# A change to a kernel

A Trainium2 kernel in Tile. Each change is traced through the code before it is run; then its result is given, and at the end why.

## The inputs

From the reference program:

~~~python
D_MODEL = 1024
BATCH = 1
SEQ = 512
DEPTH = 1
DEC_BATCH = 1
DEC_SEQ = 2048
PAST_LEN = 128
N_HEADS = 8
QK_NOPE = 64
QK_ROPE = 32
V_DIM = 64
Q_RANK = 256
KV_RANK = 128
ATTN_W = N_HEADS * V_DIM
Q_BLOCK = 128
ROPE_THETA = 10000.0
SSM_W = D_MODEL // 2
SSM_GROUP = 16
SSM_GROUPS = SSM_W // SSM_GROUP
SSM_STATE = 64
N_DIR = 2
DT_MIN = 1e-3
DT_MAX = 1e-1
IN_W = Q_RANK + KV_RANK + QK_ROPE + SSM_W
MIX_W = ATTN_W + SSM_W
D_FF = 4 * D_MODEL
EPS = 1e-6
kernel_name = "hymba_s5_mla_encoder"
_first_inputs = setup_inputs
_narrow_inputs = setup_inputs
~~~

The reference program's inputs, by name, type and shape:

~~~text
x_prompt: float32 [1, 512, 1024]
x_sample: float32 [1, 2048, 1024]
norm1_g: float32 [1, 1024]
w_in: float32 [1, 1024, 928]
q_norm_g: float32 [1, 256]
w_uq: float32 [1, 256, 768]
kv_norm_g: float32 [1, 128]
w_ukv: float32 [1, 128, 1024]
lam_re: float32 [1, 2, 32, 64]
lam_im: float32 [1, 2, 32, 64]
log_dt: float32 [1, 2, 32]
b_re: float32 [1, 2, 32, 64, 16]
b_im: float32 [1, 2, 32, 64, 16]
c_re: float32 [1, 2, 32, 16, 64]
c_im: float32 [1, 2, 32, 16, 64]
d_skip: float32 [1, 512]
w_glu: float32 [1, 512, 512]
b_glu: float32 [1, 512]
attn_out_g: float32 [1, 512]
ssm_out_g: float32 [1, 512]
w_out: float32 [1, 1024, 1024]
norm2_g: float32 [1, 1024]
w_mlp1: float32 [1, 1024, 4096]
w_mlp2: float32 [1, 4096, 1024]
final_g: float32 [1024]
~~~

## The kernel

This version passes the check below. Parts that the changes do not touch are left out, as marked.

~~~python
from contextlib import ExitStack
import numpy as np
import concourse.bass as bass
import concourse.tile as tile
from concourse import mybir
F32 = mybir.dt.float32
F32R = mybir.dt.float32r
AF = mybir.ActivationFunctionType
ALU = mybir.AluOpType
AX = mybir.AxisListType
PSUM = bass.MemoryType.PSUM
D = 1024
TP, TS = 512, 2048
T = TP + TS
NB = T // 512
H = 8
G = 32
EPS = 1e-6
SCALE = 1.0 / float(np.sqrt(96.0))
NJ = 322
FF = 4096
NG = 2
ENG = mybir.EngineType
ATT_COST = 1.2
PRE_COST = 1.28
WAIT = 7
DVE_SUM = (2, 4)
POOL_X = ()
GLU_AT = 20
GLU_LAG = 0.0
QB = 1
SPARE = True
PT = 2
MX = 3
HB = 10
SSM_COST = 6.5
V_AT = 6
UR = 3
QR = 2
E_STT = False
N2, N3 = 10, 6
K_AT = 2
S0, S1 = 5, 30
PREP_AT = 11.0
GLU_COST = 2.6
R_COST = 5.2
Q_COST = 1.0
FX, FU, FM = True, True, True
X_POOL = False
QK_COST = 0.87
ES = 16
EW = [w for w in (8, 16, 32, 64, 128, 256) if w >= ES]
SLOT = 0.5
SSM_P = 9.8
QKV = [("k", 0), ("q", 4), ("v", 0), ("q", 5), ("k", 1), ("v", 1), ("q", 0), ("k", 2), ("v", 2), ("q", 1),
       ("k", 3), ("v", 3), ("q", 2), ("q", 3)]
UH = 10
QO = 2
QP = 3
CX = 4
CB = 1
A1_COST = 5.2
DEC_SB = True
SPY = 1
MANUAL = (ENG.PE, ENG.Activation, ENG.DVE, ENG.Pool, ENG.SP)
def order(n):
    return np.arange(n).reshape(n // 8, 8).T.reshape(-1)
def result(gen):
    while True:
        try:
            next(gen)
        except StopIteration as e:
            return e.value
def paced(state):
    while state:
        s = min(state, key=lambda s: s[:2])
        try:
            r = next(s[2])
        except StopIteration:
            state.remove(s)
            continue
        s[0] += r
        yield r
class Later:
    def __init__(self):
        self.due = []
    def __bool__(self):
        return bool(self.due)
    def add(self, n, f):
        while len(self.due) < n:
            self.due.append([])
        self.due[n - 1].append(f)
    def step(self):
        for f in self.due.pop(0) if self.due else ():
            f()
class Weights:
    DMA, HI, LO = 6, 4, 3
    def __init__(self, build, pool, raw_pool, srcs):
        self.build, self.pool, self.raw_pool, self.srcs = build, pool, raw_pool, srcs
        self.raw, self.tiles = {}, {}
        self.n = [0, 0, 0]
        self.clock = self.used = 0
    def load(self, upto):
        while self.n[0] < min(upto, len(self.srcs)):
            raw = self.raw_pool.tile([128, 4, 128], F32, tag="wr", name="wr")
            self.build.dma(raw, self.srcs[self.n[0]][0])
            self.raw[self.n[0]] = raw
            self.n[0] += 1
    def cast(self, upto):
        while self.n[1] < min(upto, len(self.srcs)):
            i = self.n[1]
            self.load(i + 1)
            wh = self.pool.tile([128, 4, 128], F32R, tag="wh", name="wh")
            wl = self.pool.tile([128, 4, 128], F32R, tag="wl", name="wl")
            self.build.hi(wh, self.raw[i])
            self.tiles[i] = (wh, wl)
            self.n[1] += 1
    def rest(self, upto):
        while self.n[2] < min(upto, len(self.srcs)):
            i = self.n[2]
            self.cast(i + 1)
            wh, wl = self.tiles[i]
            self.build.lo(wl, self.raw.pop(i), wh, self.srcs[i][1])
            self.n[2] += 1
    def tick(self):
        c = self.clock
        if c % 1 == 0:
            self.rest(int(c) + self.LO)
        else:
            self.cast(int(c) + self.HI)
            self.load(int(c) + self.DMA)
        self.clock += 0.5
    def take(self):
        self.rest(self.used + 1)
        self.used += 1
        return self.tiles.pop(self.used - 1)
class Build:
    def __init__(self, tc, ins, outs):
        self.tc, self.nc, self.i, self.o = tc, tc.nc, ins, outs
        self.spare = None
    def dma(self, out, in_):
        self.nc.sync.dma_start(out=out, in_=in_)
    def hi(self, out, in_, **kw):
        self.nc.scalar.activation(out, in_, AF.Copy, **kw)
    def lo(self, out, in_, hi, eng=None):
        (eng or self.nc.vector).tensor_tensor(out, in_, hi.bitcast(F32), ALU.subtract)
    def mm3(self, ps, wh, wl, xh, xl, start=True, stop=True):
        mm = self.nc.tensor.matmul
        mm(ps, wh, xh, start=start, stop=False)
        mm(ps, wh, xl, start=False, stop=False)
        mm(ps, wl, xh, start=False, stop=stop)
    def pool(self, es, side, name, bufs, psum=False):
        kw = {"space": PSUM} if psum else {}
        return es.enter_context(self.tc.tile_pool(name=name, bufs=bufs, side=side, **kw))
    def constants(self, pool):
        nc = self.nc
        self.ones = pool.tile([128, 128], F32, name="ones")
        nc.vector.memset(self.ones, 1.0)
        self.ident = pool.tile([128, 128], F32, name="ident")
        self.dma(self.ident, self.i["ident"])
        self.mhalf = pool.tile([128, 1], F32, name="mhalf")
        nc.vector.memset(self.mhalf, -0.5)
        self.gains = pool.tile([128, 36], F32, name="gains")
# ... lines 164 to 168 left out
    def rstd(self, sq, dim, ps_pool, sp, ptag, keep=None, by=None):
        nc = self.nc
        n = sq.shape[-1] // 128
        st = ps_pool.tile([128, n], F32, tag=ptag, name="stat")
        for j in range(n):
            nc.tensor.matmul(st[:, j:j + 1], sq[:, 128 * j:128 * j + 128], self.ones[:, 0:1], start=True, stop=True)
        c = sp.tile([128, n], F32, tag="stcol", name="stcol") if keep is None else keep
# ... lines 176 to 187 left out
        r = ps_pool.tile([128, 128 * n], F32, tag=ptag, name="rstd")
# ... lines 189 to 192 left out
    def load_w(self, pool, raw_pool, name, nk, cols, step, gains=None, between=None):
        wh = pool.tile([128, nk, cols], F32R, name=name + "h")
        wl = pool.tile([128, nk, cols], F32R, name=name + "l")
        for k in range(0, nk, step):
            raw = raw_pool.tile([128, step, cols], F32, tag="wraw", name="wraw")
# ... lines 198 to 210 left out
    def ssum(self, x, n, sp, tag):
        nc = self.nc
        w = x.shape[-1]
        sq = sp.tile([128, n, w], F32, tag=tag, name=tag)
        for k in range(n):
            nc.scalar.activation(sq[:, k], x[:, k], AF.Square)
        m = n
        while m > 1:
            m //= 2
            nc.gpsimd.tensor_tensor(sq[:, 0:m], sq[:, 0:m], sq[:, m:2 * m], ALU.add)
        return sq[:, 0]
    def project_u(self, es):
        nc = self.nc
        S = "right"
        wp = self.pool(es, S, "uw", 1)
# ... lines 226 to 233 left out
        def split_x(k):
            h_ = xp.tile([128, 512], F32R, tag="xh", name="xh")
            l_ = xp.tile([128, 512], F32R, tag="xl", name="xl")
            self.hi(h_, x[:, k])
            self.lo(l_, x[:, k], h_)
            xh.append(h_)
            xl.append(l_)
        def first_x(k):
            self.dma(x[:, k], self.i["xT"][:, k, 0:512])
            split_x(k)
        x = xr.tile([128, 8, 512], F32, tag="x", name="x")
        wh, wl = self.load_w(wp, rp, "w_u", 8, 512, 1, self.g1, first_x)
        yield 0.0
        for b in range(NB):
            if b:
                x = xr.tile([128, 8, 512], F32, tag="x", name="x")
# ... lines 250 to 254 left out
            acc = sp.tile([128, 512], F32, tag="acc", name="acc", bufs=2)
            add = nc.vector if b in DVE_SUM else nc.gpsimd
            for k in range(8):
                sq = acc if k == 0 else sp.tile([128, 512], F32, tag="sq", name="sq", bufs=4)
# ... lines 259 to 262 left out
            rs = sp.tile([128, 512], F32, tag="rs", name="rs", bufs=2)
            nc.scalar.activation(rs, r, AF.Copy)
            self.dma(self.rs1[b:b + 1], rs[0:1])
            for ms in ((0, 1), (2, 3)):
                todo = [(m, pm.tile([128, 512], F32, tag="mm", name="mm")) for m in ms]
# ... lines 268 to 271 left out
                for m, ps in todo:
                    o = op.tile([128, 512], F32, tag="o", name="o")
# ... lines 274 to 276 left out
    def store_u(self, m, t0, o):
        n = o.shape[1]
        if t0 < TP:
            d, j = self.uT[m][:, t0 // 64:(t0 + n) // 64, 0:64], 64
        else:
            d, j = self.uT[m][:, (t0 - TP) // 256:(t0 - TP + n) // 256, 64:320], 256
        self.dma(d, o.rearrange("p (t j) -> p t j", j=j))
    def project_qkv(self, es):
        nc = self.nc
        S = "right"
        wp = self.pool(es, S, "qw", 1)
# ... lines 288 to 291 left out
        with ExitStack() as es_c:
# ... lines 293 to 299 left out
            def load_x(n):
                if n < 2 * NB:
                    xs[n] = []
                    for k in range(0, 8, 2):
                        x = xr.tile([128, 2, 256], F32, tag="x", name="x")
                        self.dma(x, self.i["xT"][:, k:k + 2, 256 * n:256 * n + 256])
                        xs[n] += [x[:, 0], x[:, 1]]
            def latents(b):
                later = Later()
                rs = cp.tile([128, 512], F32, tag="rs", name="rs")
                self.dma(rs, self.rs1[b:b + 1].to_broadcast([128, 512]))
                for n in (2 * b, 2 * b + 1):
                    t0 = 256 * (n % 2)
                    x, xh, xl = xs.pop(n), [], []
                    for k in range(8):
                        h_ = xp.tile([128, 256], F32R, tag="xh", name="xh")
                        l_ = xp.tile([128, 256], F32R, tag="xl", name="xl")
# ... lines 317 to 324 left out
                    for m in (2, 0, 1, 3):
                        mm = 64 if m == 3 else 128
                        ps = pm.tile([128, 512], F32, tag="mm", name="mm")[0:mm, 0:256]
# ... lines 328 to 333 left out
                        if n == 2 * b:
# ... lines 335 to 338 left out
                            c[b][m] = sp.tile([128, 512], F32, tag=f"c{m}", name=f"c{m}", bufs=2 if m == 3 else 1)
                        def out(m=m, mm=mm, ps=ps, t0=t0):
                            d = c[b][m][0:mm, t0:t0 + 256]
                            if m < 3:
                                self.hi(d, ps)
                            else:
                                nc.vector.tensor_tensor(d, ps, rs[0:mm, t0:t0 + 256], ALU.mult)
                        later.add(1, out)
                while later:
                    later.step()
                    yield 0.4
            load_x(0)
# ... lines 351 to 356 left out
    def qkv(self, b, c, normed, sp, op, pm, weights):
        nc = self.nc
        V, S, GP = nc.vector, nc.scalar, nc.gpsimd
        kvh, kvl, uqh, uql = weights
        cols = lambda m: slice(m * 128, (m + 1) * 128)
        later = Later()
        c = c.pop(b)
        def step(cost):
            later.step()
            return cost
        tok = slice(b * 512, (b + 1) * 512)
        cq_t = sp.tile([128, 512], F32, tag="cos", name="cos")
        sn_t = sp.tile([128, 512], F32, tag="sin", name="sin")
        sk_t = sp.tile([64, 512], F32, tag="sik", name="sik")
# ... lines 371 to 373 left out
        tmp = lambda n: sp.tile([128, 512], F32, tag=f"r{n}", name=f"r{n}")
# ... lines 375 to 380 left out
        for n, (ks, gains, dim) in enumerate((((2,), self.gkv, 128), ((0, 1), self.gq, 256))):
# ... lines 382 to 389 left out
            for j, k in enumerate(ks):
                ch = sp.tile([128, 512], F32R, tag=f"ch{k}", name=f"ch{k}")
                cl = sp.tile([128, 512], F32R, tag=f"cl{k}", name=f"cl{k}")
                V.scalar_tensor_tensor(c[k], c[k], gains[:, j:j + 1], r, ALU.mult, ALU.mult)
                split[k] = ch, cl
                later.add(1, lambda ch=ch, k=k: self.hi(ch, c[k]))
                later.add(2, lambda cl=cl, ch=ch, k=k: self.lo(cl, c[k], ch))
                yield step(0.8)
        for _ in range(3):
            yield step(0.6)
        normed[0] = b
        (ckh, ckl), cq = split[2], [split[0], split[1]]
        turn = [0]
        def put(ps, tile_, h_, l_, view, store):
            turn[0] += 1
            if turn[0] % PT:
                later.add(1, lambda: self.hi(h_, view(ps)))
                later.add(2, lambda: self.lo(l_, view(ps), h_))
            else:
                o = op.tile([128, 512], F32, tag="ev", name="ev")
                later.add(1, lambda: S.activation(o, ps, AF.Copy))
                later.add(1, lambda: self.hi(h_, view(o)))
                later.add(2, lambda: self.lo(l_, view(o), h_, GP))
            later.add(4, lambda: store(tile_.bitcast(F32)))
        def put_rows(ps, store, n=128):
            o = op.tile([n, 2, 512], F32R, tag="qk", name="qk")
            put(ps, o, o[:, 0], o[:, 1], lambda x: x, store)
        kr = c[3]
        t1, t2 = tmp(0)[0:32], tmp(1)[0:32]
        ko = op.tile([32, 2, 512], F32R, tag="ro", name="kro", bufs=1)
        V.tensor_tensor(t1, kr[0:32], cq_t[0:32], ALU.mult)
        V.tensor_tensor(t2, kr[32:64], sk_t[32:64], ALU.mult)
        V.tensor_tensor(t1, t1, t2, ALU.add)
        later.add(1, lambda: self.hi(ko[:, 0], t1))
        later.add(2, lambda: self.lo(ko[:, 1], t1, ko[:, 0]))
        later.add(4, lambda: self.dma(self.Kr[b], ko.bitcast(F32)))
        yield step(1.2)
        rp_ = []
        for kind, m in QKV:
            ps = pm.tile([128, 512], F32, tag="mm", name="mm")
            if kind == "k":
                self.mm3(ps, kvh[:, 0, cols(m)], kvl[:, 0, cols(m)], ckh, ckl)
                put_rows(ps, lambda o, m=m: self.dma(self.Ks[b][2 * m:2 * m + 2], o))
            elif kind == "v":
                tt = slice(m * 128, (m + 1) * 128)
                self.mm3(ps, ckh[:, tt], ckl[:, tt], kvh[:, 0, 512:], kvl[:, 0, 512:])
                vo = op.tile([128, 4, 4, 64], F32R, tag="qk", name="vo")
                put(ps, vo, vo[:, :, 1:3], vo[:, :, 0:4:3],
                    lambda x: x.rearrange("p (a e d) -> p a e d", a=4, e=2),
                    lambda o, m=m: self.dma(self.Vs[b][m], o.rearrange("p a (e s) d -> p (a e) (s d)", e=2)))
            else:
                for k in range(2):
                    self.mm3(ps, uqh[:, k, cols(m)], uql[:, k, cols(m)], *cq[k], k == 0, k == 1)
                if m < 4:
                    put_rows(ps, lambda o, m=m: self.dma(self.Qs[b][2 * m:2 * m + 2, 0:64], o))
                else:
                    c_, s_ = tmp(2 * m - 8), tmp(2 * m - 7)
                    later.add(1, lambda c_=c_, ps=ps: V.tensor_tensor(c_, ps, cq_t, ALU.mult))
                    later.add(1, lambda s_=s_, ps=ps: V.tensor_tensor(s_, ps, sn_t, ALU.mult))
                    rp_.append((c_, s_))
                    if m == 5:
                        (c1, s1), (c2, s2) = rp_
                        later.add(2, lambda: GP.tensor_tensor(c1, c1, s2, ALU.subtract))
                        later.add(2, lambda: GP.tensor_tensor(c2, c2, s1, ALU.add))
                        def rope(r_, x):
                            o = op.tile([128, 2, 512], F32R, tag="ro", name="qr", bufs=1)
                            self.hi(o[:, 0], x)
                            later.add(1, lambda: self.lo(o[:, 1], x, o[:, 0], GP))
                            later.add(3, lambda: self.dma(self.Qs[b][:, 64 + 16 * r_:80 + 16 * r_], o.bitcast(F32)))
                        later.add(4, lambda: rope(0, c1))
                        later.add(8, lambda: rope(1, c2))
            yield step(1.1)
            yield step(1.1)
        while later:
            yield step(0.8)
    def cmul(self, outr, outi, ar, ai, br, bi, t, engs, conj=False):
        e1, e2 = engs
        t1, t2 = t
        e1.tensor_tensor(t1, ar, br, ALU.mult)
        e2.tensor_tensor(t2, ai, bi, ALU.mult)
        e1.tensor_tensor(outr, t1, t2, ALU.add if conj else ALU.subtract)
        e2.tensor_tensor(t1, ai, br, ALU.mult)
        e1.tensor_tensor(t2, ar, bi, ALU.mult)
        e2.tensor_tensor(outi, t1, t2, ALU.subtract if conj else ALU.add)
    def ssm_prep(self, kp, tp):
        nc = self.nc
        V, S = nc.vector, nc.scalar
        def t32(name, pool=tp, n=32):
            return pool.tile([128, n], F32, name=name)
        par = tp.tile([128, 3, 32], F32, name="par")
# ... lines 480 to 491 left out
        c1 = 6.28125
        c2 = float(np.float32(np.round((2 * np.pi - c1) * 2 ** 21) / 2 ** 21))
# ... lines 494 to 500 left out
        S.activation(cs, r, AF.Sin, scale=0.5)
        V.tensor_tensor(cs, cs, cs, ALU.mult)
        V.tensor_scalar(cs, cs, -2.0, 1.0, ALU.mult, ALU.add)
        P = tp.tile([128, 2, 32, 9], F32, name="P")
        tm = tp.tile([128, 2, 32, 16], F32, name="tm")
# ... lines 506 to 517 left out
        e8 = tp.tile([128, 2, 32], F32, name="e8")
# ... lines 519 to 527 left out
        self.r8 = kp.tile([128, 32], F32, name="r8")
# ... lines 529 to 531 left out
        self.pin = kp.tile([128, 2, 32, 8], F32, name="pin")
        pw = tp.tile([128, 2, 32, 8], F32, name="pw")
# ... lines 534 to 537 left out
        self.pout = kp.tile([128, 2, 32, 8], F32, name="pout")
# ... lines 539 to 548 left out
        bf = tp.tile([128, 2, 32], F32, name="bf")
# ... lines 550 to 552 left out
        B = tp.tile([128, 2, 32, 16], F32, name="B")
        self.dma(B, self.i["Bm"])
        self.bb = kp.tile([128, 2, 32, 16], F32, name="bb")
# ... lines 556 to 558 left out
        C = tp.tile([128, 2, 32, 16], F32, name="C")
        self.dma(C, self.i["Cm"])
        self.Cz = kp.tile([128, 2, 32, 2, 16], F32, name="Cz")
# ... lines 562 to 566 left out
        self.Dc = kp.tile([128, 32], F32, name="Dc")
        self.dma(self.Dc, self.i["Dm"])
        self.mask = kp.tile([128, NJ], F32, name="mask")
        self.dma(self.mask, self.i["mask"])
        self.Es = kp.tile([128, 2, 32, ES], F32, name="Es")
        self.Ek = kp.tile([128, len(EW), 3, 32], F32, name="Ek")
        E, te = self.Es, tp.tile([128, 2, 32, 16], F32, name="te")
        st_ = tp.tile([128, 2, 32], F32, name="step")
# ... lines 575 to 579 left out
        while w < 512:
# ... lines 581 to 588 left out
            t1, nx = t32("sqe"), tp.tile([128, 2, 32], F32, tag="nx", name="nx")
# ... lines 590 to 596 left out
    def ssm(self, es):
        tc, nc = self.tc, self.nc
        V, S, GP, PE = nc.vector, nc.scalar, nc.gpsimd, nc.tensor
        L = "left"
        bp = self.pool(es, L, "sb", 1)
        wp = self.pool(es, L, "sw", 2)
        gp = self.pool(es, L, "sg", 2)
        ps_y = self.pool(es, L, "spy", 1, True)
        Ub = [bp.tile([128, NJ], F32, name=f"U{n}") for n in range(2)]
        for u in Ub:
            V.memset(u[:, 64:65], 0.0)
            V.memset(u[:, 321:322], 0.0)
        def prep(gb):
            gs = slice(NG * gb, NG * gb + NG)
            shp = [128, NG, 8, 16]
            bh = lambda x: x.unsqueeze(3).to_broadcast(shp)
            bt = lambda x: x.unsqueeze(2).to_broadcast(shp)
            flat = lambda x: x.rearrange("p c g t h -> p c g (t h)")
            t = {}
            def products(key, pool, tab, mat, sub, add):
                ar, ai = bh(tab[:, 0, gs]), bh(tab[:, 1, gs])
                br, bi = bt(mat[0]), bt(mat[1])
                def first():
                    t[key] = pool.tile([128, 2, NG, 8, 16], F32, tag=key, name=key)
                    t["tm"] = bp.tile([128, 2, NG, 8, 16], F32, tag="tm", name="tm")
                    GP.tensor_tensor(t["tm"][:, 0], ar, br, ALU.mult)
                return [first,
                        lambda: GP.tensor_tensor(t["tm"][:, 1], ai, bi, ALU.mult),
                        lambda: GP.tensor_tensor(t[key][:, 0], t["tm"][:, 0], t["tm"][:, 1], sub),
                        lambda: GP.tensor_tensor(t["tm"][:, 0], ai, br, ALU.mult),
                        lambda: GP.tensor_tensor(t["tm"][:, 1], ar, bi, ALU.mult),
                        lambda: GP.tensor_tensor(t[key][:, 1], t["tm"][:, 0], t["tm"][:, 1], add)]
            def skip():
                t["dd"] = bp.tile([128, NG, 16], F32, tag="dd", name="dd")
                V.tensor_tensor(t["dd"], self.ident[:, 0:16].unsqueeze(1).to_broadcast([128, NG, 16]),
                                self.Dc[:, gs].unsqueeze(2).to_broadcast([128, NG, 16]), ALU.mult)
                C = t["C"]
                GP.tensor_tensor(C, self.Cz[:, :, gs, 0], self.Cz[:, :, gs, 1], ALU.add)
            def kernel_rows():
                Mf = flat(t["M"])
                t["kw"] = kw = ps_y.tile([128, NG, 2, 16], F32, tag="y", name="kw")
                for g in range(NG):
                    gg = NG * gb + g
                    z = kw[0:16, g, 1]
                    PE.matmul(kw[:, g], Mf[:, 0, g], self.Cz[:, 0, gg], start=True, stop=False)
                    for c in range(2):
                        PE.matmul(z, Mf[:, c, g, 112:128], self.Cz[:, c, gg, 0], start=False, stop=False)
                    PE.matmul(z, self.ident[:, 0:16], t["dd"][:, g], start=False, stop=False)
                    PE.matmul(kw[:, g], Mf[:, 1, g], self.Cz[:, 1, gg], start=False, stop=True)
            def rows_out():
                t["ws"] = bp.tile([128, NG, 2, 16], F32, tag="ws", name="ws")
                V.tensor_copy(t["ws"], t["kw"])
            W = self.Wd[gb]
            def store():
                for g in range(NG):
                    st0 = W[g].rearrange("k r h -> r k h")
                    self.dma(st0[7:15], t["ws"][:, g, 1])
                    self.dma(st0[0:7], t["ws"][0:112, g, 0])
            def spread():
                t["T"] = wp.tile([128, NG, 128], F32, tag="T", name="T")
                for g in range(NG):
                    src = bass.AP(tensor=W.tensor, offset=W.offset + g * 3840, ap=[[16, 8], [240, 16], [1, 128]])
                    self.dma(t["T"][:, g], src)
            def turn():
                t["tr"] = ps_y.tile([128, 2, NG, 128], F32, tag="y", name="tr")
                for c in range(2):
                    for g in range(NG):
                        PE.transpose(t["tr"][:, c, g], flat(t["M"])[:, c, g], self.ident)
            def turned():
                t["Mt"] = wp.tile([128, 2, NG, 128], F32, tag="Mt", name="Mt")
                self.hi(t["Mt"], t["tr"])
            t["C"] = C = bp.tile([128, 2, NG, 16], F32, tag=f"C{gb % 2}", name="C")
            m = products("M", bp, self.pin, (self.bb[:, 0, gs], self.bb[:, 1, gs]), ALU.subtract, ALU.add)
            o = products("O", wp, self.pout, (C[:, 0], C[:, 1]), ALU.subtract, ALU.add)
            stages = [(-5 + n, f) for n, f in enumerate(m)] + [(1.5, skip)]
            stages += [(4, kernel_rows), (6, rows_out), (8, store), (12, spread), (14, turn), (16, turned)]
            stages += [(2.5 + 1.2 * n, f) for n, f in enumerate(o)]
            return t, sorted(stages, key=lambda s: s[0])
        def group(gg, t):
            g = gg % NG
            m_, g8 = gg // 8, gg % 8
            U = Ub[gg % 2]
            s = {}
            def load():
                src = self.uT[m_][16 * g8:16 * g8 + 16].rearrange("h t j -> t h j")
                self.dma(U[:, 0:64], src[:, :, 0:64])
                self.dma(U[:, 65:321], src[:, :, 64:320])
            def start():
                s["E"] = gp.tile([128, 3, NJ], F32, tag="E", name="E")
                S.activation(s["E"][:, 0:2, 0:ES], self.Es[:, :, gg], AF.Copy)
            def scaled(n):
                w = EW[n]
                k = min(w, NJ - w)
                E = s["E"]
                er, ei, en = (self.Ek[:, n, c, gg:gg + 1] for c in range(3))
                s["te"] = te = bp.tile([128, 2, 2, 128], F32, tag="te", name="te")
                S.activation(te[:, 1, 0, 0:k], E[:, 1, 0:k], AF.Copy, scale=en)
                S.activation(te[:, 1, 1, 0:k], E[:, 0, 0:k], AF.Copy, scale=ei)
                S.activation(te[:, 0, :, 0:k], E[:, 0:2, 0:k], AF.Copy, scale=er)
            def doubled(n):
                w = EW[n]
                k = min(w, NJ - w)
                GP.tensor_tensor(s["E"][:, 0:2, w:w + k], s["te"][:, 0, :, 0:k], s["te"][:, 1, :, 0:k], ALU.add)
            def rest():
                S.activation(s["E"][:, 2], s["E"][:, 1], AF.Copy, scale=-1.0)
            def decay():
                s["dec"] = gp.tile([128, NJ], F32, tag="dec", name="dec")
                S.activation(s["dec"], self.mask, AF.Copy, scale=self.r8[:, gg:gg + 1])
            def inner():
                s["S"] = ps_s.tile([128, 2, 512], F32, tag="S", name="S")
                for c in range(2):
                    PE.matmul(s["S"][:, c, 0:NJ], t["Mt"][:, c, g], U, start=True, stop=True)
            def rotate():
                s["r1"] = r1 = gp.tile([128, 2, NJ], F32, tag="r1", name="r1")
                Sv, E = s["S"][:, :, 0:NJ], s["E"]
                V.tensor_tensor(r1, Sv, E[:, 0:1].to_broadcast([128, 2, NJ]), ALU.mult)
                V.tensor_tensor(Sv, Sv, E[:, 2:0:-1], ALU.mult)
                V.tensor_tensor(r1, Sv[:, ::-1], r1, ALU.add)
            def scan(back):
                dec = s["dec"]
                rf, Yf = s["r1"].rearrange("p c j -> p (c j)"), s["S"].rearrange("p c j -> p (c j)")
                if not back:
                    V.memset(Yf[:, 1:2 * NJ + 1:2 * NJ - 1], 0.0)
                for c in (1, 0) if back else (0, 1):
                    f_, e_ = slice(c * NJ, c * NJ + NJ), c * NJ + NJ
                    if back:
                        b_ = slice(e_ - 1, c * NJ - 1 if c else None, -1)
                        V.tensor_tensor_scan(Yf[64:128, b_], dec[64:128, ::-1], rf[64:128, b_], 0.0, ALU.mult, ALU.add)
                    else:
                        V.tensor_tensor_scan(Yf[0:64, 2 + c * NJ:2 + e_], dec[0:64], rf[0:64, f_], 0.0,
                                             ALU.mult, ALU.add)
            def unrotate():
                Yv = s["S"].rearrange("p c j -> p (c j)")[:, 1:2 * NJ + 1].rearrange("p (c j) -> p c j", c=2)
                E, x = s["E"], s["r1"]
                V.tensor_tensor(x, Yv, E[:, 0:1].to_broadcast([128, 2, NJ]), ALU.mult)
                V.tensor_tensor(Yv, Yv, E[:, 1:3], ALU.mult)
                V.tensor_tensor(x[:, ::-1], Yv, x[:, ::-1], ALU.add)
            def outer():
                O, x = flat(t["O"]), s["r1"]
                s["y"] = yp = ps_y.tile([128, NJ], F32, tag="y", name="yp")
                PE.matmul(yp, t["T"][:, g], U, start=True, stop=False)
                for c in range(2):
                    PE.matmul(yp, O[:, 1 - c, g], x[:, 1 - c], start=False, stop=c == 1)
            def gelu():
                s["ge"] = gp.tile([128, NJ], F32, tag="ge", name="ge")
                S.activation(s["ge"], s["y"], AF.Gelu_apprx_tanh)
            def store():
                self.dma(self.gT[m_][16 * g8:16 * g8 + 16].rearrange("h t j -> t h j"), s["ge"])
            flat = lambda x: x.rearrange("p c g t h -> p c g (t h)")
            stages = [(-8, load), (-10, start)]
            step = 9.0 / len(EW)
            for n in range(len(EW)):
                stages += [(-9.5 + step * n, lambda n=n: scaled(n)), (-9.5 + step * (n + 0.6), lambda n=n: doubled(n))]
            stages += [(-0.4, rest), (-3.2, decay), (0, inner), (2, rotate), (4.5, lambda: scan(False)),
                       (5.5, lambda: scan(True)), (6.5, unrotate), (9, outer), (11, gelu), (13, store)]
            return stages
        mats = {}
        mats[0], first = prep(0)
        for _, f in first:
            f()
        yield "manual"
        ps_s = self.pool(es, L, "sps", 2, True)
        events = []
        for gb in range(1, G // NG):
            mats[gb], stages = prep(gb)
            events += [(20 * gb - 10 + s, 1, gb, f) for s, f in stages]
        for gg in range(G):
# ... lines 764 to 770 left out
    def load_glu(self, k):
        self.dma(self.w_raw, self.i["w_glu"][:, k])
        self.hi(self.w_glu[0][:, k], self.w_raw)
        self.lo(self.w_glu[1][:, k], self.w_raw, self.w_glu[0][:, k])
    def glu(self, es, wp):
        nc = self.nc
        L = "left"
# ... lines 778 to 781 left out
        bg = wp.tile([128, 4], F32, name="bg")
        self.dma(bg, self.i["b_glu"])
        nc.vector.tensor_scalar(bg, bg, 0.5, None, ALU.mult)
        later = Later()
        g, gh, gl = {}, {}, {}
        def load(b):
            g[b] = gp.tile([128, 4, 512], F32, tag="g", name="g", bufs=3)
            gv = g[b].rearrange("p m (t j) -> p m t j", j=(64 if b == 0 else 256))
            for m in range(4):
                if b == 0:
                    self.dma(gv[:, m], self.gT[m, :, ::-1, 0:64])
                else:
                    self.dma(gv[:, m], self.gT[m, :, 9 - 2 * b:7 - 2 * b if b < 4 else None:-1, 65:321])
        def split(b, k):
            if k == 0:
                gh[b] = gp.tile([128, 4, 512], F32R, tag="gh", name="gh")
                gl[b] = gp.tile([128, 4, 512], F32R, tag="gl", name="gl")
            self.hi(gh[b][:, k], g[b][:, k])
            later.add(1, lambda: self.lo(gl[b][:, k], g[b][:, k], gh[b][:, k]))
# ... lines 801 to 810 left out
        for b in range(NB):
            for m in range(4):
                c = slice(128 * m, 128 * m + 128)
                ps = pm.tile([128, 512], F32, tag="mm", name="mm")
# ... lines 815 to 819 left out
                th = op.tile([128, 512], F32, tag="th", name="th")
                so = op.tile([128, 512], F32, tag="so", name="so")
                def gate(m=m, th=th, so=so, b=b):
                    nc.vector.scalar_tensor_tensor(so, th, 1.0, g[b][:, m], ALU.add, ALU.mult)
# ... lines 824 to 834 left out
    def attention(self, es):
        tc, nc = self.tc, self.nc
        V, S, GP, PE = nc.vector, nc.scalar, nc.gpsimd, nc.tensor
        R = "right"
# ... lines 839 to 845 left out
        Vt = [cp.tile([128, 16, 3, 64], F32R, name=f"V{n}") for n in range(2)]
        Kt = [cp.tile([97, 4, 2, 512], F32R, name=f"K{n}") for n in range(2)]
        onesel = cp.tile([128, 2, 128], F32, name="onesel")
# ... lines 849 to 855 left out
        def load_q(job, pool=qp):
            q = pool.tile([97, 2, 2, 512], F32R, tag="q", name="q")
            (h, b, _, n), (h2, b2, _, _) = job
            src = self.Qs[b:b2 + 1, h] if n > 1 else self.Qs[b, h:h2 + 1:2]
            self.dma(q[0:96].bitcast(F32), src.rearrange("b p c j -> p b c j"))
            return q
        def load_k(e, k, r):
            self.dma(Kt[e][0:64].bitcast(F32), k.rearrange("b p c j -> p b c j"))
            self.dma(Kt[e][64:96].bitcast(F32), r.rearrange("b p c j -> p b c j"))
        def load_v(e, v):
            self.dma(Vt[e][:, :, e:e + 2].bitcast(F32), v.rearrange("b t p d -> p (b t) d"))
        def load(job):
            h = job[0][0]
            load_k(h % 2, self.Ks[1:5, h], self.Kr[1:5])
            return load_q(job)
        def load_vs(job):
            h = job[0][0]
            load_v(h % 2, self.Vs[1:5, :, :, h])
        def maxpass(job, q):
            mx = ep.tile([128, 8, 4], F32, tag="mx", name="mx", bufs=2)
            nc_ = job[0][3]
            for i in range(8):
                h, _, c0, _ = job[i // 4]
                for c in range(nc_):
                    if self.spare is not None and (4 * i + c) % 2:
                        ps = self.spare.tile([128, 512], F32, tag="p", name="m")
                    elif st["alone"] and (i + c) % MX:
                        ps = ps_s.tile([128, 512], F32, tag="s", name="m")
                    else:
                        ps = ps_m.tile([128, 512], F32, tag="m", name="m")
# ... lines 886 to 889 left out
            if nc_ > 1:
                m1 = ep.tile([128, 8], F32, tag="m1", name="m1", bufs=2)
# ... lines 892 to 895 left out
            ps = ps_m.tile([128, 512], F32, tag="m", name="mt")
            PE.transpose(ps[0:8, 0:128], m1, self.ident)
            nm = ep.tile([8, 128], F32R, tag="nm", name="nm", bufs=2)
# ... lines 899 to 903 left out
            def __init__(self, key, q, i):
                self.h, self.b, self.c0, slots = key
                self.e, self.q, self.n = self.h % 2, q[:, i], 4 * slots
                self.prev = self.acc = self.A = None
        late, ready = [], []
        st = {"n": 0, "open": None, "fin": None, "free": -1, "done": 0, "alone": False, "v": None}
        def tick(a=None, i=0):
            st["n"] += 1
            n = st["n"]
            if a is not None:
                k, q = Kt[a.e], a.q
                b, ks = a.c0 + i // 4, slice(i % 4 * 128, i % 4 * 128 + 128)
                ps = ps_s.tile([128, 512], F32, tag="s", name="s")
# ... lines 917 to 919 left out
                ph = pp.tile([128, 512], F32R, tag="ph", name="ph")
                pl = pp.tile([128, 512], F32R, tag="pl", name="pl")
# ... lines 922 to 927 left out
            for _ in range(2):
# ... lines 929 to 931 left out
                if st["open"] is not o:
# ... lines 933 to 935 left out
                    o.A = ps_a.tile([128, 512], F32, tag="A", name="A")
                    o.B = ps_a.tile([128, 512], F32, tag="B", name="B")
# ... lines 938 to 946 left out
            while late:
# ... lines 948 to 951 left out
                elif j == 1:
                    o.acc = ep.tile([128, 512], F32, tag="acc", name="acc", bufs=2)
# ... lines 954 to 959 left out
        def finish(a):
# ... lines 961 to 964 left out
            al = ep.tile([128, 512], F32, tag="al", name="al")
            bt = ep.tile([128, 512], F32, tag="bt", name="bt")
# ... lines 967 to 975 left out
        def flush():
            while late or ready or st["fin"] is not None:
                result(tick())
                yield 0.6
# ... lines 980 to 1008 left out
        first = None
# ... lines 1010 to 1030 left out
                    def soon(j=j):
                        qs[j + 1] = load(jobs[j + 1])
                        return maxpass(jobs[j + 1], qs[j + 1]), 34, S0, S1
# ... lines 1034 to 1037 left out
    def split(self, dst_h, dst_l, src, eng=None):
        self.hi(dst_h, src)
        self.lo(dst_l, src, dst_h, eng)
    def norm(self, xs, dim, pp, scale=1.0):
        acc = self.mt.tile([128, 512], F32, tag="acc", name="acc", bufs=1)
        for k, x in enumerate(xs):
            self.add_square(acc, x, k, scale)
            yield
        yield
        return (yield from self.rstd(acc, dim, pp, self.mt, "p"))
    def add_square(self, acc, x, k, scale=1.0):
        if k == 0:
            self.nc.scalar.activation(acc, x, AF.Square, scale=scale)
            return
        t = self.mt.tile([128, 512], F32, tag="sq", name="sq", bufs=2)
        self.nc.scalar.activation(t, x, AF.Square, scale=scale)
        self.nc.gpsimd.tensor_tensor(acc, acc, t, ALU.add)
    def mlp_pre(self, b, hx, pp, wo):
        self.spare = pp if b < 2 and SPARE else None
        nc = self.nc
        V, S, GP = nc.vector, nc.scalar, nc.gpsimd
        tok = slice(b * 512, (b + 1) * 512)
        x = hx.tile([128, 8, 512], F32, tag="xa", name="xa")
        h = hx.tile([128, 8, 512], F32R, tag="h", name="h")
        l = hx.tile([128, 8, 512], F32R, tag="l", name="l")
        cs = self.mt.tile([128, 8, 4], F32, tag="cs", name="cs", bufs=1)
# ... lines 1064 to 1073 left out
        def scale(ks, r):
            prev = None
            for k in ks:
                V.scalar_tensor_tensor(x[:, k], x[:, k], self.gm[:, k:k + 1], r, ALU.mult, ALU.mult)
                self.hi(h[:, k], x[:, k])
                if prev is not None:
                    self.lo(l[:, prev], x[:, prev], h[:, prev])
                prev = k
                yield
            self.lo(l[:, prev], x[:, prev], h[:, prev])
        def rows():
            for k in range(4):
                rr = self.mt.tile([128, 512], F32, tag="rr", name="rr", bufs=2)
                for e in range(2):
                    self.dma(rr[64 * e:64 * e + 64], dr[2 * k + e:2 * k + e + 1].to_broadcast([64, 512]))
                yield rr
        rs = rows()
# ... lines 1091 to 1103 left out
        acc = self.mt.tile([128, 512], F32, tag="acc", name="acc", bufs=1)
        self.spare = None
        for m in range(8):
            ps = pp.tile([128, 512], F32, tag="p", name="ps")
# ... lines 1108 to 1122 left out
        h = hx.tile([128, 8, 512], F32R, tag="h", name="h")
        l = hx.tile([128, 8, 512], F32R, tag="l", name="l")
        prev = None
        for k in range(8):
            t = self.mt.tile([128, 512], F32, tag="sq", name="t", bufs=2)
# ... lines 1128 to 1133 left out
    def mlp(self, b, side):
        nc = self.nc
        V, S, GP = nc.vector, nc.scalar, nc.gpsimd
        hs, ls, xa = self.streams[b]
        later = []
        todo = None
        def step():
            nonlocal todo
            for f in later.pop(0) if later else ():
                f()
            self.ws.tick()
            if todo is None:
                todo = side()
            if todo is not None:
                next(todo, None)
        def hidden():
            ps = self.mp.tile([128, 512], F32, tag="p", name="ps")
# ... lines 1151 to 1158 left out
            t = self.mt.tile([128, 512], F32, tag="t", name="t", bufs=2)
            zh = self.mz.tile([128, 512], F32R, tag="zh", name="zh")
            zl = self.mz.tile([128, 512], F32R, tag="zl", name="zl")
# ... lines 1162 to 1165 left out
        def project(zs, final):
            for m0 in (0, 4):
                ws = [self.ws.take() for _ in range(2)]
                for m in range(4):
                    step()
                    ps = self.mp.tile([128, 512], F32, tag="p", name="ps")
                    for j, ((wh, wl), (zh, zl)) in enumerate(zip(ws, zs)):
                        self.mm3(ps, wh[:, m], wl[:, m], zh, zl, j == 0, j == 1)
                        yield 0.64
                    V.tensor_tensor(xa[:, m0 + m], ps, xa[:, m0 + m], ALU.add)
                    if final is not None:
                        self.add_square(final, xa[:, m0 + m], m0 + m)
# ... lines 1178 to 1186 left out
        acc = self.mt.tile([128, 512], F32, tag="acc", name="acc", bufs=1)
# ... lines 1188 to 1192 left out
    def mlp_tail(self, b, pp):
        xa = self.streams[b][2]
        yield
        r = yield from self.rstd(self.sq, D, pp, self.mt, "p")
        yield
        for k in range(8):
            self.nc.vector.scalar_tensor_tensor(xa[:, k], xa[:, k], self.gf[:, k:k + 1], r, ALU.mult, ALU.mult)
            if k % 2:
                self.dma(self.o["yT"][:, k - 1:k + 1, b * 512:(b + 1) * 512], xa[:, k - 1:k + 1])
            yield
    def w_list(self, kind):
        P, V = self.nc.gpsimd, self.nc.vector
        if kind == "out":
            return [(self.i["w_out"][m][:, k:k + 4], V) for m in range(8) for k in (4, 0)]
        out = []
        nf = FF // 128
        for f in range(nf):
            out += [(self.i["w1"][f][:, k:k + 4], V if f == 0 else P) for k in (0, 4)]
            if f % 2 == 0 and f or f == nf - 1:
                f0 = f - 1 if f == nf - 1 else f - 2
                out += [(self.i["w2"][f0 + j][:, k:k + 4], V) for k in (0, 4) for j in range(2)]
        return out
    def mlps(self):
        self.streams = {}
        with ExitStack() as es, ExitStack() as es_r:
            L = "left"
# ... lines 1219 to 1228 left out
            def costed(gen):
                for c in gen:
                    yield c or PRE_COST
# ... lines 1232 to 1241 left out
                def gen():
                    if b > 1:
                        yield from self.mlp_tail(b - 1, mp)
                        yield from (None for _ in range(40))
                    if b + 1 < NB:
                        yield from self.mlp_pre(b + 1, hr if b % 2 else hl, mp, wo)
# ... lines 1248 to 1264 left out
        self.Qs = d([NB, H, 96, 2, 512], F32, name="Qs")
# ... lines 1266 to 1272 left out
    def left(self, upto):
        yield PREP_AT
        with ExitStack() as gl:
# ... lines 1276 to 1283 left out
            self.w_glu = [wp.tile([128, 4, 512], F32R, name="w_glu" + c) for c in "hl"]
            self.w_raw = wp.tile([128, 512], F32, name="w_raw")
# ... lines 1286 to 1289 left out
    def right(self, upto):
        self.rsc = self.rsc_pool.tile([128, NB, 4], F32, name="rsc")
# ... lines 1292 to 1303 left out
    def run(self, upto=99):
        self.scratch()
        self.flags = set()
        with ExitStack() as root:
            self.rsc_pool = self.pool(root, "left", "const", 1)
            self.constants(self.rsc_pool)
            threads = [self.left(upto), self.right(upto)]
            state = drive([[0.0, i, g, None] for i, g in enumerate(threads)], self.flags)
            if state:
                self.flags.add("manual")
                with self.tc.manual_schedule(engines=set(MANUAL)):
                    drive(state, self.flags)
# ... lines 1316 to 1335 left out
def layouts(inputs):
    f = {k: np.asarray(v) for k, v in inputs.items()}
    A = np.ascontiguousarray
# ... lines 1339 to 1359 left out
    d["cosT"] = A(np.tile(cos, (8, 1)))
    d["sinT"] = A(np.tile(sin, (8, 1)))
# ... lines 1362 to 1382 left out
def finish(yT):
    y = np.asarray(yT).transpose(1, 0, 2).reshape(D, T).T
    outs = []
    for y_, n in ((y[:TP], TP), (y[TP:], TS)):
        o = np.empty((1, n, D), np.float32)
        o[0, order(n)] = y_
        outs.append(o)
    return tuple(outs)
def kernel(**inputs):
    import concourse.bacc as bacc
    from concourse.bass_utils import run_bass_kernel_spmd
    nc = bacc.Bacc("TRN2", target_bir_lowering=False, num_devices=1)
    arrays = layouts(inputs)
    ins = {k: nc.dram_tensor(k, v.shape, mybir.dt.from_np(v.dtype), kind="ExternalInput").ap()
           for k, v in arrays.items()}
    outs = {"yT": nc.dram_tensor("yT", (128, 8, T), F32, kind="ExternalOutput").ap()}
    with tile.TileContext(nc, schedule_with_timeline_sim=True) as tc:
        Build(tc, ins, outs).run()
    r = run_bass_kernel_spmd(nc, [arrays], core_ids=[0])
    return finish(r.results[0]["yT"])
~~~

## The check

Each version is built for the chip and then run in the instruction-level simulator with its race detector on. The run must end, and the outputs must be finite and agree with the reference within bounds. A version can fail by a data race, a semaphore race, a deadlock, NaN or inf, wrong values, a read of memory that it has not written, or a refusal by the build. The simulator fills memory that was never written with NaN and refuses most reads of bytes that still belong to an earlier tile. Tile gives a tile its slot at its first write; tiles of one tag take their slots in the order in which the code first writes them, while other ready work may be reordered; a deadlock over slots is found when the kernel is built.

## Change 1, to the kernel above

~~~diff
--- before.py
+++ after.py
@@ -51,6 +51,7 @@
 ES = 16
 EW = [w for w in (8, 16, 32, 64, 128, 256) if w >= ES]
 SLOT = 0.5
+EV = 2
 SSM_P = 9.8
 QKV = [("k", 0), ("q", 4), ("v", 0), ("q", 5), ("k", 1), ("v", 1), ("q", 0), ("k", 2), ("v", 2), ("q", 1),
        ("k", 3), ("v", 3), ("q", 2), ("q", 3)]
@@ -343,7 +344,7 @@
                                 self.hi(d, ps)
                             else:
                                 nc.vector.tensor_tensor(d, ps, rs[0:mm, t0:t0 + 256], ALU.mult)
-                        later.add(1, out)
+                        later.add(2, out)
                 while later:
                     later.step()
                     yield 0.4
@@ -400,20 +401,25 @@
         normed[0] = b
         (ckh, ckl), cq = split[2], [split[0], split[1]]
         turn = [0]
-        def put(ps, tile_, h_, l_, view, store):
+        def put(ps, shape, parts, view, store):
             turn[0] += 1
-            if turn[0] % PT:
-                later.add(1, lambda: self.hi(h_, view(ps)))
-                later.add(2, lambda: self.lo(l_, view(ps), h_))
-            else:
-                o = op.tile([128, 512], F32, tag="ev", name="ev")
-                later.add(1, lambda: S.activation(o, ps, AF.Copy))
-                later.add(1, lambda: self.hi(h_, view(o)))
-                later.add(2, lambda: self.lo(l_, view(o), h_, GP))
-            later.add(4, lambda: store(tile_.bitcast(F32)))
-        def put_rows(ps, store, n=128):
-            o = op.tile([n, 2, 512], F32R, tag="qk", name="qk")
-            put(ps, o, o[:, 0], o[:, 1], lambda x: x, store)
+            via = turn[0] % PT == 0
+            t = {}
+            def first():
+                t["o"] = o = op.tile(shape, F32R, tag="qk", name="qk")
+                t["hl"] = h_, l_ = parts(o)
+                t["x"] = ps
+                if via:
+                    t["x"] = op.tile([128, 512], F32, tag="ev", name="ev")
+                    S.activation(t["x"], ps, AF.Copy)
+                self.hi(h_, view(t["x"]))
+            def second():
+                self.lo(t["hl"][1], view(t["x"]), t["hl"][0], GP if via else V)
+            later.add(EV, first)
+            later.add(EV + 1, second)
+            later.add(EV + 3, lambda: store(t["o"].bitcast(F32)))
+        def put_rows(ps, store):
+            put(ps, [128, 2, 512], lambda o: (o[:, 0], o[:, 1]), lambda x: x, store)
         kr = c[3]
         t1, t2 = tmp(0)[0:32], tmp(1)[0:32]
         ko = op.tile([32, 2, 512], F32R, tag="ro", name="kro", bufs=1)
@@ -433,8 +439,7 @@
             elif kind == "v":
                 tt = slice(m * 128, (m + 1) * 128)
                 self.mm3(ps, ckh[:, tt], ckl[:, tt], kvh[:, 0, 512:], kvl[:, 0, 512:])
-                vo = op.tile([128, 4, 4, 64], F32R, tag="qk", name="vo")
-                put(ps, vo, vo[:, :, 1:3], vo[:, :, 0:4:3],
+                put(ps, [128, 4, 4, 64], lambda o: (o[:, :, 1:3], o[:, :, 0:4:3]),
                     lambda x: x.rearrange("p (a e d) -> p a e d", a=4, e=2),
                     lambda o, m=m: self.dma(self.Vs[b][m], o.rearrange("p a (e s) d -> p (a e) (s d)", e=2)))
             else:
@@ -444,20 +449,20 @@
                     put_rows(ps, lambda o, m=m: self.dma(self.Qs[b][2 * m:2 * m + 2, 0:64], o))
                 else:
                     c_, s_ = tmp(2 * m - 8), tmp(2 * m - 7)
-                    later.add(1, lambda c_=c_, ps=ps: V.tensor_tensor(c_, ps, cq_t, ALU.mult))
-                    later.add(1, lambda s_=s_, ps=ps: V.tensor_tensor(s_, ps, sn_t, ALU.mult))
+                    later.add(EV, lambda c_=c_, ps=ps: V.tensor_tensor(c_, ps, cq_t, ALU.mult))
+                    later.add(EV, lambda s_=s_, ps=ps: V.tensor_tensor(s_, ps, sn_t, ALU.mult))
                     rp_.append((c_, s_))
                     if m == 5:
                         (c1, s1), (c2, s2) = rp_
-                        later.add(2, lambda: GP.tensor_tensor(c1, c1, s2, ALU.subtract))
-                        later.add(2, lambda: GP.tensor_tensor(c2, c2, s1, ALU.add))
+                        later.add(EV + 1, lambda: GP.tensor_tensor(c1, c1, s2, ALU.subtract))
+                        later.add(EV + 1, lambda: GP.tensor_tensor(c2, c2, s1, ALU.add))
                         def rope(r_, x):
                             o = op.tile([128, 2, 512], F32R, tag="ro", name="qr", bufs=1)
                             self.hi(o[:, 0], x)
-                            later.add(1, lambda: self.lo(o[:, 1], x, o[:, 0], GP))
-                            later.add(3, lambda: self.dma(self.Qs[b][:, 64 + 16 * r_:80 + 16 * r_], o.bitcast(F32)))
-                        later.add(4, lambda: rope(0, c1))
-                        later.add(8, lambda: rope(1, c2))
+                            later.add(2, lambda: self.lo(o[:, 1], x, o[:, 0], GP))
+                            later.add(4, lambda: self.dma(self.Qs[b][:, 64 + 16 * r_:80 + 16 * r_], o.bitcast(F32)))
+                        later.add(EV + 3, lambda: rope(0, c1))
+                        later.add(EV + 8, lambda: rope(1, c2))
             yield step(1.1)
             yield step(1.1)
         while later:
@@ -602,7 +607,7 @@
         wp = self.pool(es, L, "sw", 2)
         gp = self.pool(es, L, "sg", 2)
         ps_y = self.pool(es, L, "spy", 1, True)
-        Ub = [bp.tile([128, NJ], F32, name=f"U{n}") for n in range(2)]
+        Ub = [bp.tile([128, NJ], F32, name=f"U{n}") for n in range(3)]
         for u in Ub:
             V.memset(u[:, 64:65], 0.0)
             V.memset(u[:, 321:322], 0.0)
@@ -618,7 +623,7 @@
                 br, bi = bt(mat[0]), bt(mat[1])
                 def first():
                     t[key] = pool.tile([128, 2, NG, 8, 16], F32, tag=key, name=key)
-                    t["tm"] = bp.tile([128, 2, NG, 8, 16], F32, tag="tm", name="tm")
+                    t["tm"] = wp.tile([128, 2, NG, 8, 16], F32, tag="tm", name="tm")
                     GP.tensor_tensor(t["tm"][:, 0], ar, br, ALU.mult)
                 return [first,
                         lambda: GP.tensor_tensor(t["tm"][:, 1], ai, bi, ALU.mult),
@@ -666,16 +671,16 @@
                 t["Mt"] = wp.tile([128, 2, NG, 128], F32, tag="Mt", name="Mt")
                 self.hi(t["Mt"], t["tr"])
             t["C"] = C = bp.tile([128, 2, NG, 16], F32, tag=f"C{gb % 2}", name="C")
-            m = products("M", bp, self.pin, (self.bb[:, 0, gs], self.bb[:, 1, gs]), ALU.subtract, ALU.add)
+            m = products("M", wp, self.pin, (self.bb[:, 0, gs], self.bb[:, 1, gs]), ALU.subtract, ALU.add)
             o = products("O", wp, self.pout, (C[:, 0], C[:, 1]), ALU.subtract, ALU.add)
-            stages = [(-5 + n, f) for n, f in enumerate(m)] + [(1.5, skip)]
-            stages += [(4, kernel_rows), (6, rows_out), (8, store), (12, spread), (14, turn), (16, turned)]
-            stages += [(2.5 + 1.2 * n, f) for n, f in enumerate(o)]
+            stages = [(-12 + n, f) for n, f in enumerate(m)] + [(-4, skip)]
+            stages += [(-1, kernel_rows), (1.5, rows_out), (4, store), (9, spread), (9, turn), (12, turned)]
+            stages += [(6 + 1.2 * n, f) for n, f in enumerate(o)]
             return t, sorted(stages, key=lambda s: s[0])
         def group(gg, t):
             g = gg % NG
             m_, g8 = gg // 8, gg % 8
-            U = Ub[gg % 2]
+            U = Ub[gg % 3]
             s = {}
             def load():
                 src = self.uT[m_][16 * g8:16 * g8 + 16].rearrange("h t j -> t h j")
@@ -743,12 +748,12 @@
             def store():
                 self.dma(self.gT[m_][16 * g8:16 * g8 + 16].rearrange("h t j -> t h j"), s["ge"])
             flat = lambda x: x.rearrange("p c g t h -> p c g (t h)")
-            stages = [(-8, load), (-10, start)]
-            step = 9.0 / len(EW)
+            stages = [(-9, load), (-10, start)]
+            step = 10.0 / len(EW)
             for n in range(len(EW)):
-                stages += [(-9.5 + step * n, lambda n=n: scaled(n)), (-9.5 + step * (n + 0.6), lambda n=n: doubled(n))]
-            stages += [(-0.4, rest), (-3.2, decay), (0, inner), (2, rotate), (4.5, lambda: scan(False)),
-                       (5.5, lambda: scan(True)), (6.5, unrotate), (9, outer), (11, gelu), (13, store)]
+                stages += [(-10 + step * n, lambda n=n: scaled(n)), (-10 + step * (n + 0.5), lambda n=n: doubled(n))]
+            stages += [(0, rest), (-3.2, decay), (0, inner), (3, rotate), (4.5, lambda: scan(False)),
+                       (5.5, lambda: scan(True)), (6.5, unrotate), (14, outer), (18, gelu), (21, store)]
             return stages
         mats = {}
         mats[0], first = prep(0)
~~~

### Trace

1. The diff by hunk.
 - `EV = 2` is a new constant.
 - Latents: `later.add(1, out)` becomes 2, so the read of PSUM tag `mm` comes one step later.
 - `put`: the `qk` tile and the `ev` tile are made inside `first` (EV). `second` runs at EV+1 and the store at EV+3. `put_rows` and the `v` branch pass a shape and `parts`.
 - Rope: products at EV, GP combines at EV+1, `rope` at EV+3 and EV+8, inner delays 2 and 4; tag `ro`, bufs=1.
 - SSM: three `U` tiles, `gg % 3`; `tm` and `M` move from `bp` (1) to `wp` (2).
 - Prep stages and group stages get new times; PSUM tag `y` (one slot) is shared by `kw`, `tr`, `yp`.

2. Latents. `out` binds m, mm, ps, t0 as defaults, and `rs` is made once per b. The drain `while later` follows the `for n` loop, so every `out` is issued before the generator ends. Both halves of `c[b][m]` are therefore written. The depth of `pm` is left out.

3. `put` closures. Are `ps`, `via`, `t` rebound by a later item? All are locals or parameters of one call, so each item keeps its own. `first` sets `t["o"]`, `t["hl"]`, `t["x"]` at EV; `second` reads them at EV+1 and the store at EV+3. When `via` is true, GP reads the `ev` tile in SBUF; when false, V reads `ps`. GpSimd never gets a PSUM operand, which the Trainium skill's PSUM page forbids. The V parts `o[:, :, 1:3]` and `o[:, :, 0:4:3]` are the old views, and together they write all four slots of the tile.

4. Tag `ro`, one slot. `step` runs once after `ko`, then twice per item. Is `kro` stored before `qr` is written? `ko` has hi at step 1, lo 2, DMA 4. Items k0, q4, v0 take steps 2 to 7; q5 is added after step 7, so rope 0 runs at step 12. `Later.step` pops its list before running it, so an add of 2 inside rope lands at 14 and the add of 4 at 16. Rope 1 runs at 7+10 = 17, after 16. Its lo is at 19 and its DMA at 21. The order in code is write, lo, store, next write, so this slot closes.

5. Tags r0 to r3. `t1`, `t2` are read last at steps 1 and 2; q4 writes r0 and r1 at step 3+2 = 5. q5 writes r2 and r3 at step 9, and the GP combines come at step 10, once all four products exist. c1 is last read at 14, c2 at 19. The final `while later` drains before the next block. No stale read.

6. PSUM tag `mm`. An item's ps is written before two steps. Non-via reads are hi at the second step and lo at the first step after the next item's matmuls. The tile now lives past the next allocation. With one slot, PE would wait for a V instruction issued later; that lo needs only the hi, already issued on ScalarE. A cycle would need V work before the lo that depends on PE work behind the blocked matmul. The pool depth and the exact interleaving are left out; the lo is one 1.1 step away. This remains a possible deadlock, not shown by the printed lines.

7. SSM time base. Prep events are at 20gb-10+s; the group base is left out. The old `turned` at 20gb+6 must precede `inner` of group 2gb, so a base of 10gg+0 cannot hold. Base 10gg+10 puts the old users of `y` at 4-6 (tr), 9-11, 14-16 (kw), 19-21 modulo 20, evenly spaced. That base is an inference from the passing timing.

8. Tag `y` with the new times and that base, modulo 20. `kw` is 20gb-11 to -8.5, that is 9 to 11.5. `tr` is 19 to 22. `yp` of even groups is 24 to 28, that is 4 to 8, and of odd groups 14 to 18. The order is yp 4-8, kw 9-11.5, yp 14-18, tr 19-22, with no interleaving. PE never waits for a `y` read issued behind it. The deadlock suspicion on the single slot closes under this base.

9. `M` lives from its first write at -10 to `turn` at 9, 19 units against a period of 20. M(gb+1) is first written at 10, after M(gb) is read at 9. One slot would not be short; `wp` has 2, and M(gb+2) is first written at 30. `tm`: O(gb) uses it 6 to 12, M(gb+1) 8 to 13, two live tiles in two slots. Each gb has its own `t`, and in one gb M ends at -7 before O replaces `t["tm"]` at 6, so no name is mixed.

10. `O(gb)` is first written at 20gb-1.6 and last read by `outer` of 2gb+1 at 20gb+34; O(gb+2) is first written at 20gb+38.4. `T` starts at 20gb-1 and its successor's successor at 20gb+39. `Mt` is written at 20gb+2, last read at 20gb+20, reused at +42. `C{gb % 2}` and `dd` each end before their next write. Two slots suffice.

11. Group tiles. `te` is scaled at -10, -8, ..., -2 (step 10/5 = 2) and doubled at -9, ..., -1; the next group's first scaled is at 0. `E` runs -10 to 6.5 and is reused at 10. `r1` runs 3 to 14, reused at 23. `ge` runs 18 to 21, reused at 38. `S` runs 0 to 6.5, reused at 20. `U` is loaded at -9 and read until 14; load(gg+3) is at 21. The third U also gets its memsets of columns 64 and 321, and loads fill 0:64 and 65:321, so all 322 columns are written.

12. Ties. `start` and scaled(0) share -10; `rest` and `inner` share 0; doubled(0) shares -9 with load; spread and turn share 9. A stable sort by time keeps start before scaled(0). Prep's sort uses `key=lambda s: s[0]`. The sort of `events` is left out; a bare tuple sort would compare functions and raise. Scaled n and doubled n otherwise alternate and keep E's prefix complete: widths 16 to 256, last k = 66, reaching 322.

13. Prep order: skip -4 precedes kernel_rows -1, which needs `dd` and M (ended -7). rows_out 1.5, store 4, spread 9 keep `Wd` written before read, and `turned` at 12 leaves `inner` at relative 20. For gb=0 the sorted list runs whole, in the same dependency order.

14. Space. U adds 1312 bytes (1288 padded to 32), M and `tm` 2048 each: 5408 bytes per partition. The total cannot be formed from the printed lines; a refusal stays possible.

15. Weighing. Nothing certain was found. Open risks, first met first: SBUF space or the event sort at build, then the longer life of `mm` tiles against an unseen depth. The new times fit the single `y` slot exactly, so a pass is the forecast.

Verdict before the run: it passes the check (chance of passing: 75 in 100).

### Result

The version passed the check.

## Why change 1 passed

A near version deadlocked:

~~~text
DeadlockException: Deadlock detected!
Tile tm_1829 (needed by I-1830, InstTensorTensor from kernel.py::627) is waiting for a slot of tag 'tm' (without tag= or offset=, a tile's tag is its name) of pool 'sb' (bufs=1); all of that tag's slots are held by tm_1788.
Tile rs_1998 (needed by I-1999, InstDMACopy from kernel.py::143) is waiting for a slot of tag 'rs' (without tag= or offset=, a tile's tag is its name) of pool 'cw' (bufs=1); all of that tag's slots are held by rs_1529.
Tile yp_1949 (needed by I-1950, InstMatmult from kernel.py::742) is waiting for a slot of tag 'y' of pool 'spy' (bufs=1); all of that tag's slots are held by tr_1852.
[cut]
~~~

From that version to this one:

~~~diff
--- before.py
+++ after.py
@@ -624,5 +624,5 @@
                 def first():
                     t[key] = pool.tile([128, 2, NG, 8, 16], F32, tag=key, name=key)
-                    t["tm"] = bp.tile([128, 2, NG, 8, 16], F32, tag="tm", name="tm")
+                    t["tm"] = wp.tile([128, 2, NG, 8, 16], F32, tag="tm", name="tm")
                     GP.tensor_tensor(t["tm"][:, 0], ar, br, ALU.mult)
                 return [first,
~~~

The riskiest place is tag `tm`. In units of the prep clock, the products of O(gb) run at `6 + 1.2 * n`: 6, 7.2, 8.4, 9.6, 10.8, 12. The products of M(gb+1) now run at `-12 + n` one period later: 8, 9, 10, 11, 12, 13. `first` of M(gb+1) therefore makes a new `tm` at 8, after O(gb) has written only its two halves. O(gb) still reads its own `tm` at 8.4 and 12, and all twelve instructions go to GP.

With `t["tm"] = wp.tile(...)` from pool `sw` (bufs=2), the new tile takes the second slot. A third `tm` comes only at 26, after both have ended.

The near version takes it from `bp`, pool `sb` with bufs=1. Its message says that tm_1829, needed by I-1830, waits for the slot held by tm_1788. Likely tm_1788 is O's tile and I-1830 is M's first product: the GP instructions that would free the slot stand behind the one waiting for it. The waits for `rs` and `yp` likely follow from this stall. The rule comes from the message and the code: a slot is free only after the last access of its tile, and under `manual_schedule` that access must not stand behind the write that waits for the only slot. The build gave no program.

On a chip. No chip run of this version is shown, and a pass in the simulator leaves that open.

The trace in hindsight. The forecast was right. Step 9 decided it: O(gb) uses `tm` from 6 to 12, M(gb+1) from 8 to 13, two live tiles in two slots. It did not say that one slot would put O's reads behind M's write on GP.

Step 5 is false in "`t1`, `t2` are read last at steps 1 and 2": `t2` is last read by the V add before step 1, and `t1` by hi at step 1 and lo at step 2.

Steps 7, 8, 10, 11 and 13 rest on an inferred group base of 10gg+10, whose line is left out; step 9 needs only the printed prep times. Step 6 rests on the unseen depth of `mm`, step 12 on the unseen sort of `events`, step 14 on an unformed total. The pass settles these three doubts for the build and simulator; it does not prove the base.

To carry over. When stages on one engine that `manual_schedule` orders are moved to new times, list the lifetimes of every scratch tag they share across neighbouring iterations, and check that a new tile's first write never stands ahead of the last access that frees its only slot.
